# A change to a kernel

A Trainium2 kernel in Tile for eight cores. Each change is traced through the code before it is run; then its result is given, and at the end why.

## The inputs

From the reference program:

~~~python
D_MODEL = 1024
BATCH = 1
SEQ = 512
DEPTH = 1
N_HEADS_A = 8
HEAD_DIM = 64
N_KV_GROUPS = 2
Q_PER_GROUP = N_HEADS_A // N_KV_GROUPS
D_ATTN = N_HEADS_A * HEAD_DIM
D_KV = N_KV_GROUPS * HEAD_DIM
CMP_BLOCK = 32
CMP_STRIDE = 16
CMP_HIDDEN = 256
SLC_BLOCK = 64
N_SELECT = 16
N_LOCAL = 2
WINDOW = 512
Q_CHUNK = 128
ATTN_SCALE = HEAD_DIM ** -0.5
NEG = -1e30
FORCE_SCORE = 1e4
D_RNN = D_MODEL
N_RNN_BLOCKS = 16
RNN_BLOCK = D_RNN // N_RNN_BLOCKS
CONV_WIDTH = 4
LRU_C = 8.0
D_FF = 4 * D_MODEL
EPS = 1e-6
IN_SIZES = (D_ATTN, D_KV, D_KV, D_KV, D_KV, D_KV, D_KV, N_HEADS_A * 3, D_RNN, D_RNN, D_MODEL, D_MODEL)
IN_SPLITS = tuple(int(v) for v in np.cumsum(IN_SIZES)[:-1])
D_IN = int(sum(IN_SIZES))
kernel_name = "hybrid_nsa_rglru_gated_block"
~~~

The reference program's inputs, by name, type and shape, before any split over the cores:

~~~text
x: bfloat16 [1, 512, 1024]
norm1_w: bfloat16 [1, 1024]
w_in: bfloat16 [1, 1024, 5400]
cmp_pos_k: bfloat16 [1, 32, 64]
cmp_pos_v: bfloat16 [1, 32, 64]
cmp_k_w1: bfloat16 [1, 2048, 256]
cmp_k_w2: bfloat16 [1, 256, 64]
cmp_v_w1: bfloat16 [1, 2048, 256]
cmp_v_w2: bfloat16 [1, 256, 64]
conv_w: bfloat16 [1, 4, 1024]
conv_b: bfloat16 [1, 1024]
lru_w_a: bfloat16 [1, 16, 64, 64]
lru_b_a: bfloat16 [1, 1024]
lru_w_i: bfloat16 [1, 16, 64, 64]
lru_b_i: bfloat16 [1, 1024]
lru_lambda: bfloat16 [1, 1024]
w_up_attn: bfloat16 [1, 512, 1024]
w_up_rnn: bfloat16 [1, 1024, 1024]
w_out: bfloat16 [1, 1024, 1024]
norm2_w: bfloat16 [1, 1024]
mlp_w1: bfloat16 [1, 1024, 4096]
mlp_w2: bfloat16 [1, 4096, 1024]
final_norm_w: bfloat16 [1024]
~~~

## The kernel

This version passes the check below.

~~~python
from contextlib import ExitStack
import concourse.bass as bass
import concourse.tile as tile
from concourse import mybir
ALL = ("core_a", "core_b", "hbm")
BF = mybir.dt.bfloat16
F32 = mybir.dt.float32
AF = mybir.ActivationFunctionType
OP = mybir.AluOpType
AX = mybir.AxisListType
NEG = -1e30
EPS = 1e-6
GROUPS = [list(range(8))]
def input_shard_spec():
    return {
        "conv_w": (None, None, ALL),
        "conv_b": (None, ALL),
        "lru_w_a": (None, ALL, None, None),
        "lru_b_a": (None, ALL),
        "lru_w_i": (None, ALL, None, None),
        "lru_b_i": (None, ALL),
        "lru_lambda": (None, ALL),
        "cmp_k_w1": (None, None, ("core_b", "hbm")),
        "cmp_v_w1": (None, None, ("core_b", "hbm")),
        "w_up_attn": (None, None, ALL),
        "w_up_rnn": (None, None, ALL),
        "mlp_w1": (None, None, ALL),
        "mlp_w2": (None, ALL, None),
    }
def kernel(tc, ins, outs):
    nc = tc.nc
    x, out = ins["x"][0], outs[0][0]
    w_in = ins["w_in"][0]
    pid = nc.sync.partition_id()
    grp = pid // 4
    ET = mybir.EngineType
    ordered = {ET.PE, ET.DVE, ET.Activation, ET.Pool, ET.SP}
    with tc.sbuf_pool(name="sb", bufs=1) as sb, tc.psum_pool(name="ps", bufs=1) as psp, tc.manual_schedule(engines=ordered), ExitStack() as stack:
        def T(name, shape, dt=BF, tag=None):
            return sb.tile(shape, dt, name=name, tag=tag or name)
        nbuf = {"z": 3, "s": 3, "o": 2}
        def ps(tag, shape=(128, 512), dt=F32):
            return psp.tile(list(shape), dt, name=tag, tag=tag, bufs=nbuf[tag])
        mm = nc.tensor.matmul
        act = nc.scalar.activation
        vts = nc.vector.tensor_scalar
        vtt = nc.vector.tensor_tensor
        stt = nc.vector.scalar_tensor_tensor
        nc.scalar.preload_act_table_set("natural_log_exp_and_others")
        ident = T("ident", [128, 128])
        nc.gpsimd.memset(ident[:], 1.0)
        nc.gpsimd.affine_select(ident[:], ident[:], pattern=[[-1, 128]], compare_op=OP.is_equal, fill=0.0, base=0, channel_multiplier=1)
        epsc = T("epsc", [128, 1], F32)
        nc.vector.memset(epsc[:], EPS)
        tiny = T("tiny", [128, 1], F32)
        nc.vector.memset(tiny[:], 1e-36)
        kvA = T("kvA", [64, 8, 512])
        hgA = T("hgA", [128, 8, 32])
        rnA = [T(f"rnA{c}", [128, 8, 256]) for c in range(2)]
        attA = [T(f"attA{c}", [128, 8, 128]) for c in range(2)]
        mgA = [T(f"mgA{c}", [128, 8, 32]) for c in range(2)]
        x2A = [T(f"x2A{c}", [128, 8, 256]) for c in range(2)]
        yA = [[T("yA0", [128, 8, 256])], [T(f"yA1{h}", [128, 8, 128]) for h in range(2)]]
        oA = [T("oA0", [128, 8, 256])] + [T(f"oA1{h}", [64, 8, 256]) for h in range(2)]
        landing = [t[:] for t in (kvA, hgA, *rnA, *attA, *mgA, *x2A, *yA[0], *yA[1], *oA)]
        cc = stack.enter_context(tc.collective(replica_groups=GROUPS, shared_outs=landing, sems=len(landing)))
        sems = iter(cc.sems)
        def exchange(dst, src, **pattern):
            recv = next(sems)
            inc = cc.remote_dma_broadcast_einops(dst, src, remote_sem=recv, **pattern)
            cc.wait_inc(recv, inc, acquire=[dst])
        GATHER = dict(repeat="R p f -> S p R f")
        SCATTER = dict(rearrange="R p S f -> S p R f")
        xt = T("xt", [128, 4, 1024], tag="B")
        for i in range(4):
            nc.sync.dma_start(out=xt[:, i, :], in_=x[i * 128:(i + 1) * 128, :])
        vecn = T("vecn", [8, 128])
        nc.scalar.dma_start(out=vecn[:], in_=ins["norm1_w"][0].rearrange("(a b) -> a b", b=128))
        vecs = T("vecs", [16, 128])
        for i, t in enumerate((ins["norm2_w"][0], ins["final_norm_w"][:])):
            nc.scalar.dma_start(out=vecs[8 * i:8 * i + 8, :], in_=t.rearrange("(a b) -> a b", b=128))
        vecb = T("vecb", [32, 136])
        nc.gpsimd.dma_start(out=vecb[0:4, 0:128], in_=ins["conv_w"][0])
        for i, k in enumerate(("conv_b", "lru_b_a", "lru_b_i", "lru_lambda")):
            nc.gpsimd.dma_start(out=vecb[4 + i:5 + i, 0:128], in_=ins[k][:, :])
        pos = T("pos", [32, 128])
        nc.gpsimd.dma_start(out=pos[:, 0:64], in_=ins["cmp_pos_k"][0])
        nc.gpsimd.dma_start(out=pos[:, 64:128], in_=ins["cmp_pos_v"][0])
        def wload(dst, col, n, j0=0, j1=8):
            nc.sync.dma_start(out=dst[:, j0:j1], in_=w_in[128 * j0:128 * j1, bass.ds(col, n)].rearrange("(j p) c -> p j c", p=128))
        wqk = T("wqk", [128, 8, 2, 64])
        wload(wqk[:, :, 1, :], pid * 128 - grp * 448 + 768, 64)
        wload(wqk[:, :, 0, :], pid * 64, 64)
        wxr = T("wxr", [128, 8, 128])
        wload(wxr[:], pid * 128 + 1304, 128)
        wc = T("wc", [128, 8, 2, 64])
        wload(wc[:, :, 0, :], grp * 64 + 512, 64)
        wload(wc[:, :, 1, :], grp * 64 + 640, 64)
        cw1 = T("cw1", [128, 32, 64])
        wgr = T("wgr", [128, 8, 128])
        for lo, k in ((0, "cmp_k_w1"), (64, "cmp_v_w1")):
            nc.sync.dma_start(out=cw1[lo:lo + 64, :, :], in_=ins[k][0].rearrange("(a d) h -> d a h", d=64))
            if lo == 0:
                wload(wgr[:], pid * 128 + 2328, 128)
        wg3 = T("wg3", [128, 8, 3])
        wga = T("wga", [128, 8, 128])
        wgb = T("wgb", [128, 8, 128])
        xo = T("xo", [64, 1024])
        wua = T("wua", [128, 8, 128])
        wua_src = ins["w_up_attn"][0].rearrange("(h d) c -> d h c", d=64)
        wur = T("wur", [128, 8, 128])
        wo = T("wo", [128, 8, 1024])
        w1 = T("w1", [128, 8, 512])
        w2 = T("w2", [128, 4, 1024])
        def gate(dst, src, eng=nc.gpsimd):
            eng.tensor_copy(dst, src)
        cw2k = T("cw2k", [128, 4, 128])
        cw2v = T("cw2v", [128, 4, 64])
        wa = T("wa", [128, 128])
        wi = T("wi", [128, 128])
        nc.vector.memset(wa[:], 0.0)
        nc.vector.memset(wi[:], 0.0)
        nc.vector.memset(cw2k[:], 0.0)
        nc.vector.memset(cw2v[:], 0.0)
        for t, k in ((wa, "lru_w_a"), (wi, "lru_w_i")):
            nc.gpsimd.dma_start(out=t[0:64, 0:64], in_=ins[k][0, 0])
            nc.gpsimd.dma_start(out=t[64:128, 64:128], in_=ins[k][0, 1])
        nc.gpsimd.dma_start(out=cw2k[0:64, :, 0:64], in_=ins["cmp_k_w2"][0].rearrange("(j p) c -> p j c", p=64))
        nc.gpsimd.dma_start(out=cw2v[64:128, :, :], in_=ins["cmp_v_w2"][0].rearrange("(j p) c -> p j c", p=64))
        onesd = T("onesd", [128, 128])
        nc.vector.memset(onesd[:], 1.0 / 1024.0)
        g4 = (nc.vector.partition_id() // 4) * 4
        xr = T("xr", [128, 515])
        nc.vector.memset(xr[:, 0:3], 0.0)
        hg = T("hg", [128, 32])
        nc.vector.memset(hg[:], 0.0)
        kcT = T("kcT", [128, 32])
        qsc = T("qsc", [128, 1], F32)
        nc.vector.memset(qsc[0:64, :], 0.125)
        nc.vector.memset(qsc[64:128, :], 1.0)
        pC = T("pC", [128, 4, 32])
        nc.vector.memset(pC[:], 0.0)
        vecp = ps("o", [128, 24], BF)
        nc.tensor.transpose(vecp[:, 0:8], vecn[:], ident[0:8, 0:8])
        vec = T("vec", [128, 24], F32)
        nc.vector.tensor_copy(vec[:, 0:8], vecp[:, 0:8])
        n1w, n2w, fw = vec[:, 0:8], vec[:, 8:16], vec[:, 16:24]
        junk = T("junk", [128, 1024], tag="gel")
        ssq = T("ssq", [128, 4], F32)
        msq = T("msq", [128, 4], F32)
        rstd = T("rstd", [128, 4], F32)
        rhi, rlo = T("rhi", [128, 4]), T("rlo", [128, 4])
        xnT = T("xnT", [128, 8, 512])
        for h in range(2):
            for i in (2 * h, 2 * h + 1):
                act(junk[:], xt[:, i, :], AF.Square, accum_out=ssq[:, i:i + 1])
            if h == 1:
                act(msq[:], ssq[:], AF.Ln, scale=1.0 / 1024.0, bias=epsc[:])
                act(rstd[:], msq[:], AF.Exp, scale=-0.5)
            for j2 in range(4):
                tp = ps("z" if j2 % 2 else "s", [128, 2, 256], BF)
                for e in range(2):
                    for i in range(2):
                        j = 2 * j2 + e
                        nc.tensor.transpose(tp[:, e, i * 128:(i + 1) * 128], xt[:, 2 * h + i, j * 128:(j + 1) * 128], ident[:])
                for e in range(2):
                    j = 2 * j2 + e
                    d = xnT[:, j, 256 * h:256 * h + 256]
                    if e == 1 and h == 1 and j2 >= 2:
                        act(d, tp[:, e, :], AF.Copy, scale=n1w[:, j:j + 1])
                    else:
                        nc.vector.tensor_scalar_mul(d, tp[:, e, :], n1w[:, j:j + 1])
                if h == 1 and j2 == 2:
                    nc.vector.tensor_copy(rhi[:], rstd[:])
                    vtt(rlo[:], rstd[:], rhi[:], op=OP.subtract)
        rb = T("rb", [128, 512], F32)
        def row_broadcast():
            rbp = ps("s")
            for i in range(4):
                for n, r in enumerate((rhi, rlo)):
                    mm(rbp[:, 128 * i:128 * i + 128], lhsT=r[:, i:i + 1].to_broadcast([128, 128]), rhs=ident[:], start=(n == 0), stop=(n == 1))
            nc.scalar.copy(rb[:], rbp[:])
        def proj(lhs, tag="z"):
            p = ps(tag)
            for j in range(8):
                mm(p[:], lhsT=lhs(j), rhs=xnT[:, j, :], start=(j == 0), stop=(j == 7))
            return p
        qkp = ps("z")
        for h in range(2):
            for j in range(8):
                mm(qkp[:, 256 * h:256 * h + 256], lhsT=wqk[:, j, :, :], rhs=xnT[:, j, 256 * h:256 * h + 256], start=(j == 0), stop=(j == 7))
            if h == 0:
                vecq = ps("s", [128, 80], BF)
                nc.tensor.transpose(vecq[:, 0:8], vecb[0:8, 0:128], ident[0:8, 0:8])
                nc.tensor.transpose(vecq[:, 32:64], pos[:], ident[0:32, 0:32])
                nc.tensor.transpose(vecq[:, 64:80], vecs[:], ident[0:16, 0:16])
                row_broadcast()
        vecc = T("vecc", [128, 8], F32)
        nc.vector.tensor_copy(vecc[:], vecq[:, 0:8])
        posT = T("posT", [128, 32])
        nc.vector.tensor_copy(posT[:], vecq[:, 32:64])
        nc.vector.tensor_copy(vec[:, 8:24], vecq[:, 64:80])
        cvw, cvb, ba, bi, lam = vecc[:, 0:4], vecc[:, 4:5], vecc[:, 5:6], vecc[:, 6:7], vecc[:, 7:8]
        sp8 = T("sp8", [128, 6], F32)
        nc.vector.tensor_scalar_mul(sp8[:, 0:1], lam, -1.0)
        vtt(sp8[:, 1:2], lam, sp8[:, 0:1], op=OP.min)
        act(sp8[:, 2:3], sp8[:, 1:2], AF.Exp)
        act(sp8[:, 3:4], sp8[:, 2:3], AF.Ln, bias=1.0)
        nc.scalar.preload_act_table_set("gelu_apprx_tanh_and_others")
        cvd = T("cvd", [128, 4, 128])
        for i in range(4):
            nc.gpsimd.tensor_scalar_mul(cvd[:, i, :], ident[:], cvw[:, i:i + 1])
        qT = T("qT", [128, 512])
        stt(qT[:], in0=qkp[:], scalar=qsc[:, 0:1], in1=rb[:], op0=OP.mult, op1=OP.mult)
        exchange(kvA[:], qT[64:128, :], **GATHER)
        gate(wga[:, 0, 0:1], qT[:, 0:1])
        wload(wga[:], pid * 128 + 3352, 128)
        wload(wgb[:], pid * 128 + 4376, 128)
        wload(wg3[:], pid * 3 + 1280, 3)
        nc.sync.dma_start(out=wua[0:64, :, :], in_=wua_src)
        def load_wur(q):
            nc.sync.dma_start(out=wur[:, 4 * q:4 * q + 4, :], in_=ins["w_up_rnn"][0, 512 * q:512 * q + 512, :].rearrange("(j p) c -> p j c", p=128))
        load_wur(0)
        xrp = proj(lambda j: wxr[:, j, :])
        stt(sp8[:, 4:5], in0=sp8[:, 0:1], scalar=0.0, in1=sp8[:, 3:4], op0=OP.max, op1=OP.add)
        nc.vector.tensor_scalar_mul(sp8[:, 5:6], sp8[:, 4:5], -4.0)
        nc.vector.tensor_scalar_mul(sp8[:, 4:5], sp8[:, 4:5], 4.0)
        cpos, cneg = sp8[:, 4:5], sp8[:, 5:6]
        hb = T("hb", [128, 2], F32)
        nc.vector.tensor_scalar_mul(hb[:, 0:1], ba, 0.5)
        nc.vector.tensor_scalar_mul(hb[:, 1:2], bi, 0.5)
        vtt(xr[:, 3:515], xrp[:], rb[:], op=OP.mult)
        cp = proj(lambda j: wc[:, j, :, :])
        xcp = ps("z")
        for i in range(4):
            mm(xcp[:], lhsT=cvd[:, i, :], rhs=xr[:, i:i + 512], start=(i == 0), stop=(i == 3))
        kcvc = T("kcvc", [128, 512])
        vtt(kcvc[:], cp[:], rb[:], op=OP.mult)
        xcb = T("xcb", [128, 512])
        act(xcb[:], xcp[:], AF.Identity, bias=cvb)
        kT = [T("ks", [128, 512]), T("kw", [128, 512])]
        vaug = T("vaug", [128, 4, 2, 64])
        hgl = T("hgl", [128, 4, 32])
        vcaug = T("vcaug", [32, 64])
        nc.gpsimd.memset(kT[0][64:128, :], 0.0)
        nc.gpsimd.memset(kT[1][64:128, :], 0.0)
        mk = T("mk", [128, 128])
        nc.gpsimd.memset(mk[:], 0.0)
        nc.gpsimd.affine_select(mk[:], mk[:], pattern=[[-1, 128]], compare_op=OP.is_ge, fill=NEG, base=0, channel_multiplier=1)
        mkc = T("mkc", [128, 4, 31])
        nc.gpsimd.memset(mkc[:], 0.0)
        nc.gpsimd.affine_select(mkc[:], mkc[:], pattern=[[128, 4], [-16, 31]], compare_op=OP.is_ge, fill=NEG, base=-31, channel_multiplier=1)
        def load_kb(hf):
            vtt(kb[:, :, hf * 16:hf * 16 + 16],
                kcvc[:, hf * 16:hf * 16 + 496].rearrange("p (n s) -> p n s", s=16),
                posT[:, hf * 16:hf * 16 + 16].unsqueeze(1).to_broadcast([128, 31, 16]), op=OP.add)
        def load_wo(q, n):
            nc.sync.dma_start(out=wo[:, q:q + n, :], in_=ins["w_out"][0, 128 * q:128 * (q + n), :].rearrange("(j p) c -> p j c", p=128))
        def load_w1(q, n):
            nc.sync.dma_start(out=w1[:, q:q + n, :], in_=ins["mlp_w1"][0, 128 * q:128 * (q + n), :].rearrange("(j p) c -> p j c", p=128))
        def load_w2(q):
            nc.sync.dma_start(out=w2[:, 2 * q:2 * q + 2, :], in_=ins["mlp_w2"][0, 256 * q:256 * q + 256, :].rearrange("(j p) c -> p j c", p=128))
        kb = T("kb", [128, 31, 32])
        vd = T("vd", [128, 512])
        load_kb(0)
        load_kb(1)
        tr, ti_ = T("tr", [128, 512], F32), T("ti", [128, 512], F32)
        u, av, bv = T("u", [128, 512], F32), T("av", [128, 512], F32), T("bv", [128, 512], F32)
        gr, gel = T("gr", [128, 512], F32), T("gel", [128, 512], F32)
        gas, gbs = T("gas", [128, 512], F32), T("gbs", [128, 512], F32)
        grp_ = ps("z")
        def proj_gr(j0, j1):
            for j in range(j0, j1):
                mm(grp_[:], lhsT=wgr[:, j, :], rhs=xnT[:, j, :], start=(j == 0), stop=(j == 7))
        proj_gr(0, 4)
        rp, ip = ps("z"), ps("z")
        mm(rp[:], lhsT=wa[:], rhs=xcb[:], start=True, stop=True)
        mm(ip[:], lhsT=wi[:], rhs=xcb[:], start=True, stop=True)
        proj_gr(4, 8)
        hk, hv = ps("o", [128, 31]), ps("o", [128, 31])
        for a in range(32):
            for t, lo in ((hk, 0), (hv, 64)):
                mm(t[lo:lo + 64, :], lhsT=cw1[lo:lo + 64, a, :], rhs=kb[lo:lo + 64, :, a], start=(a == 0), stop=(a == 31), tile_position=(lo, lo))
        act(tr[:], rp[:], AF.Tanh, scale=0.5, bias=hb[:, 0:1])
        act(ti_[:], ip[:], AF.Tanh, scale=0.5, bias=hb[:, 1:2])
        act(u[:], tr[:], AF.Tanh, scale=cpos, bias=cpos)
        for a in range(2):
            nc.vector.tensor_copy(vd[64 * a:64 * a + 64, :], kvA[:, bass.ds(g4 + 2 * a + 1, 1), :].squeeze(1))
        for a in range(2):
            nc.vector.tensor_copy(kT[a][0:64, :], kvA[:, bass.ds(g4 + 2 * a, 1), :].squeeze(1))
        dfw = T("dfw", [128, 8, 128])
        vtp = ps("s", [128, 4, 128], BF)
        for i in range(4):
            nc.tensor.transpose(vtp[:, i, :], vd[:, 128 * i:128 * i + 128], ident[:])
        vtt(gr[:], grp_[:], rb[:], op=OP.mult)
        act(gel[:], gr[:], AF.Gelu_apprx_tanh)
        act(hg[0:64, 0:31], hk[0:64, :], AF.Gelu_apprx_tanh)
        act(hg[64:128, 0:31], hv[64:128, :], AF.Gelu_apprx_tanh)
        exchange(hgA[:], hg[:], **GATHER)
        gate(wur[:, 4, 0:1], hg[:, 0:1])
        load_wur(1)
        for c in range(2):
            nc.sync.dma_start(out=xo[32 * c:32 * c + 32, :], in_=x[bass.ds(pid * 32 + 256 * c, 32), :])
        load_wo(0, 2)
        load_wo(2, 2)
        nc.scalar.preload_act_table_set("natural_log_exp_and_others")
        nc.vector.tensor_copy(vaug[:], vtp[:].rearrange("p i (a d) -> p i a d", a=2))
        negm = T("negm", [128, 3, 4])
        scm = T("scm", [128, 4, 31], F32)
        attT = [T("attT0", [128, 128]), T("attT1", [128, 128])]
        dsum = T("dsum", [128, 3, 4], F32)
        sfac = T("sfac", [128, 3, 4], F32)
        gt = T("gt", [128, 4, 3], F32)
        raw, prob, pT = {}, {}, {}
        def row_scores(a, qis):
            sp = ps("s")
            off = 0
            for qi in qis:
                nk = 128 * (qi + 1)
                v = sp[:, off:off + nk]
                mm(v, lhsT=qT[:, qi * 128:(qi + 1) * 128], rhs=kT[a][:, 0:nk], start=True, stop=False)
                mm(v[:, nk - 128:nk], lhsT=ident[:], rhs=mk[:], start=False, stop=True)
                nc.vector.tensor_reduce(negm[:, a, qi:qi + 1], v, axis=AX.X, op=OP.max, negate=True)
                raw[a, qi] = v
                off += nk
        def row_exp(a, qi):
            prob[a, qi] = T(f"p{a}{qi}", [128, 128 * (qi + 1)])
            act(prob[a, qi][:], raw[a, qi], AF.Exp, bias=negm[:, a, qi:qi + 1], accum_out=dsum[:, 1 + a, qi:qi + 1])
        def weights(g0, g1, q0, q1):
            v = sfac[:, g0:g1, q0:q1]
            stt(v, in0=gt[:, q0:q1, g0:g1].rearrange("p i g -> p g i"), scalar=1.0, in1=dsum[:, g0:g1, q0:q1], op0=OP.add, op1=OP.mult)
            nc.vector.reciprocal(v, v)
        dg = {}
        def diag(g, qi, eng=nc.vector):
            dg[g, qi] = T(f"dg{g}{qi}", [128, 128])
            eng.tensor_scalar_mul(dg[g, qi][:], ident[:], sfac[:, g, qi:qi + 1])
        def transposed(a, qis, copy):
            n = sum(qi + 1 for qi in qis)
            tp = ps("s", [128, 128 * n])
            t = T(f"pT{a}{qis[0]}", [128, 128 * n])
            off = 0
            for qi in qis:
                for kb in range(qi + 1):
                    mm(tp[:, off:off + 128], lhsT=prob[a, qi][:, kb * 128:kb * 128 + 128], rhs=dg[1 + a, qi][:], start=True, stop=True)
                    pT[a, qi, kb] = t[:, off:off + 128]
                    off += 128
            copy(t[:], tp[:])
        def transposed_cmp(c, copy):
            tp = ps("s", [32, 256])
            t = T(f"pTc{c}", [32, 256])
            for i in range(2):
                mm(tp[:, 128 * i:128 * i + 128], lhsT=pC[:, 2 * c + i, :], rhs=dg[0, 2 * c + i][:], start=True, stop=True)
                pT[2, 2 * c + i] = t[:, 128 * i:128 * i + 128]
            copy(t[:], tp[:])
        def values(c):
            atp = ps("o", [128, 128])
            for i in range(2):
                qi = 2 * c + i
                o = atp[64 * i:64 * i + 64, :]
                pos_ = dict(tile_position=(0, 64 * i))
                for a in range(2):
                    for kb in range(qi + 1):
                        mm(o, lhsT=vaug[:, kb, a, :], rhs=pT[a, qi, kb], start=(a == 0 and kb == 0), stop=False, **pos_)
                mm(o, lhsT=vcaug[:], rhs=pT[2, qi], start=False, stop=True, **pos_)
            nc.vector.tensor_copy(attT[c][:], atp[:])
            exchange(attA[c][:], attT[c][:], **GATHER)
        row_scores(0, (0, 1))
        row_scores(1, (0, 1))
        gp = ps("z", [128, 4, 4])
        for i in range(4):
            for j in range(8):
                mm(gp[:, i, 0:3], lhsT=xnT[:, j, i * 128:(i + 1) * 128], rhs=wg3[:, j, :], start=(j == 0), stop=(j == 7))
        vtt(gt[:], gp[:, :, 0:3], rstd[:].unsqueeze(2).to_broadcast([128, 4, 3]), op=OP.mult)
        nc.vector.tensor_scalar_max(gt[:], gt[:], -80.0)
        nc.vector.tensor_copy(hgl[:], hgA[:, bass.ds(g4, 4), :])
        kcp = ps("o", [128, 32])
        vcp = ps("o", [32, 64])
        for i in range(4):
            mm(kcp[:], lhsT=cw2k[:, i, :], rhs=hgl[:, i, :], start=(i == 0), stop=(i == 3))
        for i in range(4):
            mm(vcp[:], lhsT=hgl[:, i, :], rhs=cw2v[:, i, :], start=(i == 0), stop=(i == 3))
        nc.vector.tensor_copy(kcT[:], kcp[:])
        nc.vector.tensor_copy(vcaug[:], vcp[:])
        hs = T("hs", [128, 512], F32)
        rnT = [T("rnT0", [128, 256]), T("rnT1", [128, 256])]
        def decay(c):
            sl = slice(256 * c, 256 * c + 256)
            act(av[:, sl], tr[:, sl], AF.Exp, scale=cneg, bias=cneg)
            act(bv[:, sl], av[:, sl], AF.Square)
        def drive(c):
            sl = slice(256 * c, 256 * c + 256)
            stt(u[:, sl], in0=bv[:, sl], scalar=1.0, in1=u[:, sl], op0=OP.add, op1=OP.mult)
        def root(c):
            sl = slice(256 * c, 256 * c + 256)
            act(bv[:, sl], u[:, sl], AF.Ln, scale=0.25, bias=tiny[:])
            act(bv[:, sl], bv[:, sl], AF.Exp, scale=0.5)
        def recur(c):
            sl = slice(256 * c, 256 * c + 256)
            vtt(bv[:, sl], bv[:, sl], ti_[:, sl], op=OP.mult)
            nc.vector.tensor_tensor_scan(hs[:, sl], av[:, sl], bv[:, sl], 0.0 if c == 0 else hs[:, 255:256], op0=OP.mult, op1=OP.add)
        def recur_out(c):
            sl = slice(256 * c, 256 * c + 256)
            vtt(rnT[c][:], hs[:, sl], gel[:, sl], op=OP.mult)
            exchange(rnA[c][:], rnT[c][:], **GATHER)
        m1, m2 = T("m1", [128, 512], F32), T("m2", [128, 512], F32)
        mg = [T(f"mg{c}", [128, 8, 32]) for c in range(2)]
        uprs = {}
        def up_rnn(c):
            uprs[c] = ps("z", [128, 256])
            for j in range(8):
                mm(uprs[c][:], lhsT=wur[:, j, :], rhs=rnA[c][:, j, :], start=(j == 0), stop=(j == 7))
        def up(c):
            t0 = 256 * c
            ups = [ps("s", [128, 128]), ps("s", [128, 128])]
            for h in range(8):
                for b in range(2):
                    mm(ups[b][:], lhsT=wua[64 * b:64 * b + 64, h, :], rhs=attA[c][64 * b:64 * b + 64, h, :], start=(h == 0), stop=(h == 7))
            stt(m2[:, t0:t0 + 256], in0=gbs[:, t0:t0 + 256], scalar=1.0, in1=uprs[c][:], op0=OP.add, op1=OP.mult)
            for b in range(2):
                s = slice(t0 + 128 * b, t0 + 128 * b + 128)
                stt(m1[:, s], in0=gas[:, s], scalar=1.0, in1=ups[b][:], op0=OP.add, op1=OP.mult)
            vtt(mg[c][:].rearrange("p s t -> p (s t)"), m1[:, t0:t0 + 256], m2[:, t0:t0 + 256], op=OP.add)
            exchange(mgA[c][:], mg[c][:], **SCATTER)
            if c == 0:
                gate(w1[:, 0, 0:1], mg[0][:, 0, 0:1], nc.vector)
                for q in (0, 4):
                    load_w1(q, 4)
        decay(0)
        drive(0)
        act(gt[:], gt[:], AF.Exp, scale=-1.0)
        row_exp(0, 0)
        row_exp(0, 1)
        nc.gpsimd.tensor_scalar_add(ti_[:], ti_[:], 1.0)
        nc.gpsimd.tensor_tensor(ti_[:], ti_[:], xcb[:], op=OP.mult)
        nc.gpsimd.tensor_copy(wua[64:128, :, :], wua[0:64, :, :])
        root(0)
        row_exp(1, 0)
        row_exp(1, 1)
        scp = ps("o", [128, 4, 32])
        for qi in range(4):
            mm(scp[:, qi, 0:31], lhsT=qT[:, qi * 128:(qi + 1) * 128], rhs=kcT[:, 0:31], start=True, stop=True)
        vtt(scm[:], scp[:, :, 0:31], mkc[:], op=OP.add)
        nc.vector.tensor_reduce(negm[:, 2, :], scm[:], axis=AX.X, op=OP.max, negate=True)
        nc.vector.tensor_scalar_min(negm[:, 2, :], negm[:, 2, :], 1e29)
        vtt(scm[:], scm[:], negm[:, 2, :].unsqueeze(2).to_broadcast([128, 4, 31]), op=OP.add)
        act(pC[:, :, 0:31], scm[:], AF.Exp)
        gap = ps("z")
        def proj_ga(j0, j1):
            for j in range(j0, j1):
                mm(gap[:], lhsT=wga[:, j, :], rhs=xnT[:, j, :], start=(j == 0), stop=(j == 7))
        proj_ga(0, 6)
        weights(1, 3, 0, 2)
        for a in range(2):
            for qi in range(2):
                diag(1 + a, qi)
        transposed(0, (0, 1), nc.scalar.copy)
        decay(1)
        transposed(1, (0, 1), nc.vector.tensor_copy)
        nc.vector.tensor_reduce(dsum[:, 0, :], pC[:], axis=AX.X, op=OP.add)
        nc.vector.tensor_scalar_max(dsum[:, 0, :], dsum[:, 0, :], 1e-20)
        weights(0, 1, 0, 4)
        diag(0, 0)
        diag(0, 1)
        proj_ga(6, 8)
        transposed_cmp(0, nc.vector.tensor_copy)
        recur(0)
        recur_out(0)
        gate(wo[:, 4, 0:1], rnT[0][:, 0:1])
        load_wo(4, 1)
        nc.scalar.preload_act_table_set("exp_and_others")
        gbp = ps("z")
        def proj_gb(j0, j1):
            for j in range(j0, j1):
                mm(gbp[:], lhsT=wgb[:, j, :], rhs=xnT[:, j, :], start=(j == 0), stop=(j == 7))
        proj_gb(0, 2)
        values(0)
        drive(1)
        proj_gb(2, 8)
        gate(wo[:, 5, 0:1], attT[0][:, 0:1], nc.vector)
        load_wo(5, 3)
        xop = ps("o", [128, 8, 64], BF)
        for j in range(8):
            nc.tensor.transpose(xop[:, j, :], xo[:, j * 128:(j + 1) * 128], ident[0:64, 0:64])
        xoT = T("xoT", [128, 8, 64], F32)
        vtt(gas[:], gap[:], rb[:], op=OP.mult)
        act(gas[:], gas[:], AF.Tanh, scale=0.5)
        vtt(gbs[:], gbp[:], rb[:], op=OP.mult)
        act(gbs[:], gbs[:], AF.Tanh, scale=0.5)
        nc.scalar.copy(xoT[:], xop[:])
        nc.scalar.preload_act_table_set("natural_log_exp_and_others")
        root(1)
        for d in range(8):
            nc.gpsimd.tensor_scalar_mul(dfw[:, d, :], ident[:], fw[:, d:d + 1])
        up_rnn(0)
        row_scores(0, (2,))
        up(0)
        row_exp(0, 2)
        for a, qi in ((0, 3), (1, 2), (1, 3)):
            row_scores(a, (qi,))
            row_exp(a, qi)
        x2b, x2 = [T(f"x2b{c}", [128, 256]) for c in range(2)], [T(f"x2{c}", [128, 8, 32], F32) for c in range(2)]
        ms2 = T("ms2", [128, 32], F32)
        dup = (1, 4)
        ep3 = [T(f"ep3{c}", [128, 32, n], F32) for c, n in enumerate(dup)]
        part = T("part", [128, 1], F32)
        nc.gpsimd.memset(part[:], 1.0 / 128.0)
        sq2 = [T(f"sq2{c}", [128, 8, 32]) for c in range(2)]
        def resid(c):
            x2p = ps("o", [128, 8, 32])
            for d in range(8):
                for j in range(8):
                    mm(x2p[:, d, :], lhsT=wo[:, j, d * 128:(d + 1) * 128], rhs=mgA[c][:, j, :], start=(j == 0), stop=(j == 7))
            stt(x2[c][:], in0=x2p[:], scalar=0.5, in1=xoT[:, :, 32 * c:32 * c + 32], op0=OP.mult, op1=OP.add)
            vtt(x2b[c][:].rearrange("p (d t) -> p d t", t=32), x2[c][:], n2w.unsqueeze(2).to_broadcast([128, 8, 32]), op=OP.mult)
            exchange(x2A[c][:], x2b[c][:], **GATHER)
            act(sq2[c][:], x2[c][:], AF.Square)
        def mean_square(c):
            msp = ps("o", [128, 32])
            for d in range(8):
                mm(msp[:], lhsT=onesd[:], rhs=sq2[c][:, d, :], start=(d == 0), stop=(d == 7))
            nc.vector.tensor_scalar_add(ms2[:], msp[:], EPS)
            many = ms2[:].unsqueeze(2).to_broadcast([128, 32, dup[c]])
            stt(ep3[c][:], in0=many, scalar=EPS, in1=many, op0=OP.mult, op1=OP.mult)
            vtt(x2[c][:], x2[c][:], ms2[:].unsqueeze(1).to_broadcast([128, 8, 32]), op=OP.mult)
        h2 = [[T(f"h2{i}{c}", [128, 256]) for i in range(4)] for c in range(2)]
        def mlp_up(c, i, between=None):
            x2v = x2A[c][:].rearrange("p r (d t) -> p d r t", t=32)
            hp = ps("z", [128, 256])
            for j in range(8):
                mm(hp[:], lhsT=w1[:, j, i * 128:(i + 1) * 128], rhs=x2v[:, j], start=(j == 0), stop=(j == 7))
            if between:
                between()
            rl = T(f"rl{c}{i}", [128, 256], F32, tag=("tr", "u")[i % 2])
            act(rl[:], hp[:], AF.Relu)
            vtt(h2[c][i][:], rl[:], rl[:], op=OP.mult)
        yins = {}
        def mlp_down(c, h, a=0, b=4):
            n = 32 if h is None else 16
            t0 = 0 if h is None else 16 * h
            if a == 0:
                yins[c, h] = T(f"yin{c}{h}", [128, 8, 8 * n], tag=("B", "D")[c] if h is None else f"yin{h}")
            yin = yins[c, h]
            def rows(yp, d2, i):
                rhs = h2[c][i][:].rearrange("p (r t) -> p r t", t=32)[:, :, t0:t0 + n]
                for e in range(2):
                    d = 2 * d2 + e
                    mm(yp[:, e, :], lhsT=w2[:, i, d * 128:(d + 1) * 128], rhs=rhs, start=(i == 0 and e == 0), stop=(i == 3 and e == 1))
            def evacuate(yp, d2):
                src = yp[:].rearrange("p e (s t) -> p s e t", t=n)
                dst = yin[:].rearrange("p s (d t) -> p s d t", t=n)[:, :, 2 * d2:2 * d2 + 2, :]
                if d2 % 2 == 0:
                    nc.vector.tensor_copy(dst, src)
                else:
                    nc.scalar.copy(dst, src)
            early = {}
            if a == 0 and h != 1:
                for d2 in range(min(b, 2)):
                    early[d2] = ps("s", [128, 2, 8 * n])
                    for i in range(3):
                        rows(early[d2], d2, i)
            for d2 in range(a, b):
                yp = early.get(d2) or ps("s", [128, 2, 8 * n])
                for i in range(3 if d2 in early else 0, 4):
                    rows(yp, d2, i)
                evacuate(yp, d2)
            if b == 4:
                exchange(yA[c][h or 0][:], yin[:], **SCATTER)
        x3 = T("x3", [128, 8, 32])
        x3z = [T(f"x3z{h}", [128, 516]) for h in range(2)]
        for h in range(2):
            nc.gpsimd.memset(x3z[h][:], 0.0)
        x3s = [T(f"x3s{h}", [128, 8, 16]) for h in range(2)]
        sq3 = T("sq3", [128, 8, 32])
        sq3z = [T(f"sq3z{h}", [128, 8, 16, 4]) for h in range(2)]
        ysum = T("ysum", [128, 8, 32], F32)
        ob = [T("ob0", [128, 256])] + [T(f"ob1{h}", [64, 256]) for h in range(2)]
        s4 = T("s4", [128, 4, 128], F32)
        def final_sum0(b):
            ys = ysum[:].rearrange("p d t -> p (d t)")
            if b == 0:
                nc.vector.tensor_reduce(ys[:, 0:128], yA[0][0][:, :, 0:128].rearrange("p r f -> p f r"), axis=AX.X, op=OP.add)
                add = nc.gpsimd.tensor_tensor
                add(s4[:], yA[0][0][:, 0:4, 128:256], yA[0][0][:, 4:8, 128:256], op=OP.add)
                add(s4[:, 0:2], s4[:, 0:2], s4[:, 2:4], op=OP.add)
                add(ys[:, 128:256], s4[:, 0], s4[:, 1], op=OP.add)
            else:
                vtt(x3[:], ysum[:], x2[0][:], op=OP.add)
                act(sq3[:], x3[:], AF.Square)
        def final_sum1(h):
            ysp = ps("o", [128, 8, 16])
            for r in range(8):
                mm(ysp[:].rearrange("p d t -> p (d t)"), lhsT=ident[:], rhs=yA[1][h][:, r, :], start=(r == 0), stop=(r == 7))
            spread = x3z[h][:].rearrange("p (j s) -> p j s", s=129)[:, :, 0:128].rearrange("p j (e t k) -> p j e t k", e=2, k=4)[:, :, :, :, 0]
            vtt(x3s[h][:], ysp[:], x2[1][:, :, 16 * h:16 * h + 16], op=OP.add)
            act(sq3z[h][:], x3s[h][:].unsqueeze(3).to_broadcast([128, 8, 16, 4]), AF.Square)
            nc.vector.tensor_copy(spread, x3s[h][:].rearrange("p (j e) t -> p j e t", e=2))
        def rms(name, stp):
            s3 = T(name, [stp.shape[0], 2], F32)
            act(s3[:, 0:1], stp[:], AF.Ln)
            act(s3[:, 1:2], s3[:, 0:1], AF.Exp, scale=-0.5)
            return s3
        def normalize(o, opp, s3):
            nc.vector.tensor_scalar_mul(o[:], opp[:].rearrange("p a b -> p (a b)"), s3[:, 1:2])
        def final0():
            stp = ps("s", [128, 1])
            for j in range(4):
                q = slice(32 * j, 32 * j + 32)
                mm(stp[q, :], lhsT=ep3[0][:, :, 0], rhs=part[:], start=True, stop=False, tile_position=(0, 32 * j))
                for d in range(8):
                    mm(stp[q, :], lhsT=sq3[:, d, :], rhs=onesd[:, 0:1], start=False, stop=(d == 7), tile_position=(0, 32 * j))
            opp = ps("o", [128, 2, 128])
            for d in range(8):
                j = d // 2
                mm(opp[32 * j:32 * j + 32, d % 2, :], lhsT=x3[:, d, :], rhs=dfw[:, d, :], start=True, stop=True, tile_position=(0, 32 * j))
            normalize(ob[0], opp, rms("s30", stp))
            exchange(oA[0][:], ob[0][:], **GATHER)
        def store0():
            nc.vector.tensor_copy(oA[0][:, 0, 0:1], oA[0][:, 0, 0:1])
            dst = out[0:256, :].rearrange("(r t) (j f) -> j t r f", t=32, f=256)
            for j in range(4):
                nc.sync.dma_start(out=dst[j], in_=oA[0][32 * j:32 * j + 32])
        def final1(h):
            opp = ps("o", [64, 2, 128])
            for e in range(2):
                for j in range(4):
                    d = 2 * j + e
                    mm(opp[:, e, :], lhsT=x3z[h][:, 64 * d:64 * d + 64], rhs=dfw[:, d, :], start=(j == 0), stop=(j == 3))
            stp = ps("s", [64, 1])
            mm(stp[:], lhsT=ep3[1][:, 16 * h:16 * h + 16, :], rhs=part[:], start=True, stop=False)
            for d in range(8):
                mm(stp[:], lhsT=sq3z[h][:, d, :, :], rhs=onesd[:, 0:1], start=False, stop=(d == 7))
            return opp, rms(f"s31{h}", stp)
        def store1(h, opp, s3):
            normalize(ob[1 + h], opp, s3)
            exchange(oA[1 + h][:], ob[1 + h][:], **GATHER)
            nc.sync.dma_start(out=out[256:512, :].rearrange("(r g t) (j f) -> g (t j) r f", g=2, t=16, f=256)[h], in_=oA[1 + h][:])
        weights(1, 3, 2, 4)
        for qi in (2, 3):
            for g in (1, 2):
                diag(g, qi)
        for qi in (2, 3):
            diag(0, qi, nc.gpsimd)
        resid(0)
        transposed_cmp(1, nc.scalar.copy)
        transposed(0, (2,), nc.scalar.copy)
        transposed(0, (3,), nc.vector.tensor_copy)
        transposed(1, (2,), nc.scalar.copy)
        transposed(1, (3,), nc.vector.tensor_copy)
        values(1)
        recur(1)
        recur_out(1)
        gate(w2[:, 0, 0:1], rnT[1][:, 0:1])
        load_w2(0)
        mlp_up(0, 0)
        gate(w2[:, 2, 0:1], attT[1][:, 0:1])
        load_w2(1)
        mlp_up(0, 1)
        up_rnn(1)
        mlp_up(0, 2, lambda: up(1))
        mlp_up(0, 3)
        mean_square(0)
        mlp_down(0, None, 0, 1)
        resid(1)
        mlp_down(0, None, 1, 4)
        mean_square(1)
        mlp_up(1, 0)
        mlp_up(1, 1)
        final_sum0(0)
        mlp_up(1, 2)
        mlp_up(1, 3)
        final_sum0(1)
        mlp_down(1, 0, 0, 2)
        final0()
        mlp_down(1, 0, 2, 4)
        mlp_down(1, 1)
        store0()
        final_sum1(0)
        o10 = final1(0)
        final_sum1(1)
        store1(0, *o10)
        store1(1, *final1(1))
~~~

## The check

Each version is built for the chip and then run in the instruction-level simulator with its race detector on. The run must end, and the outputs must be finite and agree with the reference within bounds. A version can fail by a data race, a semaphore race, a deadlock, NaN or inf, wrong values, a read of memory that it has not written, or a refusal by the build. The simulator fills memory that was never written with NaN and refuses most reads of bytes that still belong to an earlier tile. Tile gives a tile its slot at its first write; tiles of one tag take their slots in the order in which the code first writes them, while other ready work may be reordered; a deadlock over slots is found when the kernel is built.

## Change 1, to the kernel above

~~~diff
--- before.py
+++ after.py
@@ -305,6 +305,27 @@
         load_wo(2, 2)
         nc.scalar.preload_act_table_set("natural_log_exp_and_others")
         nc.vector.tensor_copy(vaug[:], vtp[:].rearrange("p i (a d) -> p i a d", a=2))
+        hs = T("hs", [128, 512], F32)
+        rnT = [T("rnT0", [128, 256]), T("rnT1", [128, 256])]
+        def decay(c):
+            sl = slice(256 * c, 256 * c + 256)
+            act(av[:, sl], tr[:, sl], AF.Exp, scale=cneg, bias=cneg)
+            act(bv[:, sl], av[:, sl], AF.Square)
+        def drive(c):
+            sl = slice(256 * c, 256 * c + 256)
+            stt(u[:, sl], in0=bv[:, sl], scalar=1.0, in1=u[:, sl], op0=OP.add, op1=OP.mult)
+        def root(c):
+            sl = slice(256 * c, 256 * c + 256)
+            act(bv[:, sl], u[:, sl], AF.Ln, scale=0.25, bias=tiny[:])
+            act(bv[:, sl], bv[:, sl], AF.Exp, scale=0.5)
+        def recur(c):
+            sl = slice(256 * c, 256 * c + 256)
+            vtt(bv[:, sl], bv[:, sl], ti_[:, sl], op=OP.mult)
+            nc.vector.tensor_tensor_scan(hs[:, sl], av[:, sl], bv[:, sl], 0.0 if c == 0 else hs[:, 255:256], op0=OP.mult, op1=OP.add)
+        def recur_out(c):
+            sl = slice(256 * c, 256 * c + 256)
+            vtt(rnT[c][:], hs[:, sl], gel[:, sl], op=OP.mult)
+            exchange(rnA[c][:], rnT[c][:], **GATHER)
         negm = T("negm", [128, 3, 4])
         scm = T("scm", [128, 4, 31], F32)
         attT = [T("attT0", [128, 128]), T("attT1", [128, 128])]
@@ -320,15 +341,16 @@
                 v = sp[:, off:off + nk]
                 mm(v, lhsT=qT[:, qi * 128:(qi + 1) * 128], rhs=kT[a][:, 0:nk], start=True, stop=False)
                 mm(v[:, nk - 128:nk], lhsT=ident[:], rhs=mk[:], start=False, stop=True)
-                nc.vector.tensor_reduce(negm[:, a, qi:qi + 1], v, axis=AX.X, op=OP.max, negate=True)
                 raw[a, qi] = v
                 off += nk
+            for qi in qis:
+                nc.vector.tensor_reduce(negm[:, a, qi:qi + 1], raw[a, qi], axis=AX.X, op=OP.max, negate=True)
         def row_exp(a, qi):
             prob[a, qi] = T(f"p{a}{qi}", [128, 128 * (qi + 1)])
             act(prob[a, qi][:], raw[a, qi], AF.Exp, bias=negm[:, a, qi:qi + 1], accum_out=dsum[:, 1 + a, qi:qi + 1])
         def weights(g0, g1, q0, q1):
             v = sfac[:, g0:g1, q0:q1]
-            stt(v, in0=gt[:, q0:q1, g0:g1].rearrange("p i g -> p g i"), scalar=1.0, in1=dsum[:, g0:g1, q0:q1], op0=OP.add, op1=OP.mult)
+            stt(v, in0=dsum[:, g0:g1, q0:q1], scalar=1e-20, in1=gt[:, q0:q1, g0:g1].rearrange("p i g -> p g i"), op0=OP.max, op1=OP.mult)
             nc.vector.reciprocal(v, v)
         dg = {}
         def diag(g, qi, eng=nc.vector):
@@ -349,7 +371,7 @@
             tp = ps("s", [32, 256])
             t = T(f"pTc{c}", [32, 256])
             for i in range(2):
-                mm(tp[:, 128 * i:128 * i + 128], lhsT=pC[:, 2 * c + i, :], rhs=dg[0, 2 * c + i][:], start=True, stop=True)
+                mm(tp[:, 128 * i:128 * i + 128], lhsT=pC[:, 2 * c + i, :], rhs=ident[:], start=True, stop=True)
                 pT[2, 2 * c + i] = t[:, 128 * i:128 * i + 128]
             copy(t[:], tp[:])
         def values(c):
@@ -372,6 +394,8 @@
                 mm(gp[:, i, 0:3], lhsT=xnT[:, j, i * 128:(i + 1) * 128], rhs=wg3[:, j, :], start=(j == 0), stop=(j == 7))
         vtt(gt[:], gp[:, :, 0:3], rstd[:].unsqueeze(2).to_broadcast([128, 4, 3]), op=OP.mult)
         nc.vector.tensor_scalar_max(gt[:], gt[:], -80.0)
+        act(gt[:], gt[:], AF.Exp, scale=-1.0)
+        decay(0)
         nc.vector.tensor_copy(hgl[:], hgA[:, bass.ds(g4, 4), :])
         kcp = ps("o", [128, 32])
         vcp = ps("o", [32, 64])
@@ -380,28 +404,9 @@
         for i in range(4):
             mm(vcp[:], lhsT=hgl[:, i, :], rhs=cw2v[:, i, :], start=(i == 0), stop=(i == 3))
         nc.vector.tensor_copy(kcT[:], kcp[:])
+        drive(0)
+        nc.vector.tensor_scalar_add(gt[:], gt[:], 1.0)
         nc.vector.tensor_copy(vcaug[:], vcp[:])
-        hs = T("hs", [128, 512], F32)
-        rnT = [T("rnT0", [128, 256]), T("rnT1", [128, 256])]
-        def decay(c):
-            sl = slice(256 * c, 256 * c + 256)
-            act(av[:, sl], tr[:, sl], AF.Exp, scale=cneg, bias=cneg)
-            act(bv[:, sl], av[:, sl], AF.Square)
-        def drive(c):
-            sl = slice(256 * c, 256 * c + 256)
-            stt(u[:, sl], in0=bv[:, sl], scalar=1.0, in1=u[:, sl], op0=OP.add, op1=OP.mult)
-        def root(c):
-            sl = slice(256 * c, 256 * c + 256)
-            act(bv[:, sl], u[:, sl], AF.Ln, scale=0.25, bias=tiny[:])
-            act(bv[:, sl], bv[:, sl], AF.Exp, scale=0.5)
-        def recur(c):
-            sl = slice(256 * c, 256 * c + 256)
-            vtt(bv[:, sl], bv[:, sl], ti_[:, sl], op=OP.mult)
-            nc.vector.tensor_tensor_scan(hs[:, sl], av[:, sl], bv[:, sl], 0.0 if c == 0 else hs[:, 255:256], op0=OP.mult, op1=OP.add)
-        def recur_out(c):
-            sl = slice(256 * c, 256 * c + 256)
-            vtt(rnT[c][:], hs[:, sl], gel[:, sl], op=OP.mult)
-            exchange(rnA[c][:], rnT[c][:], **GATHER)
         m1, m2 = T("m1", [128, 512], F32), T("m2", [128, 512], F32)
         mg = [T(f"mg{c}", [128, 8, 32]) for c in range(2)]
         uprs = {}
@@ -411,89 +416,79 @@
                 mm(uprs[c][:], lhsT=wur[:, j, :], rhs=rnA[c][:, j, :], start=(j == 0), stop=(j == 7))
         def up(c):
             t0 = 256 * c
-            ups = [ps("s", [128, 128]), ps("s", [128, 128])]
+            ups = ps("s", [128, 2, 128])
             for h in range(8):
                 for b in range(2):
-                    mm(ups[b][:], lhsT=wua[64 * b:64 * b + 64, h, :], rhs=attA[c][64 * b:64 * b + 64, h, :], start=(h == 0), stop=(h == 7))
+                    mm(ups[:, b, :], lhsT=wua[64 * b:64 * b + 64, h, :], rhs=attA[c][64 * b:64 * b + 64, h, :], start=(h == 0 and b == 0), stop=(h == 7 and b == 1))
             stt(m2[:, t0:t0 + 256], in0=gbs[:, t0:t0 + 256], scalar=1.0, in1=uprs[c][:], op0=OP.add, op1=OP.mult)
-            for b in range(2):
-                s = slice(t0 + 128 * b, t0 + 128 * b + 128)
-                stt(m1[:, s], in0=gas[:, s], scalar=1.0, in1=ups[b][:], op0=OP.add, op1=OP.mult)
+            stt(m1[:, t0:t0 + 256], in0=gas[:, t0:t0 + 256], scalar=1.0, in1=ups[:].rearrange("p b t -> p (b t)"), op0=OP.add, op1=OP.mult)
             vtt(mg[c][:].rearrange("p s t -> p (s t)"), m1[:, t0:t0 + 256], m2[:, t0:t0 + 256], op=OP.add)
             exchange(mgA[c][:], mg[c][:], **SCATTER)
             if c == 0:
                 gate(w1[:, 0, 0:1], mg[0][:, 0, 0:1], nc.vector)
                 for q in (0, 4):
                     load_w1(q, 4)
-        decay(0)
-        drive(0)
-        act(gt[:], gt[:], AF.Exp, scale=-1.0)
-        row_exp(0, 0)
-        row_exp(0, 1)
-        nc.gpsimd.tensor_scalar_add(ti_[:], ti_[:], 1.0)
-        nc.gpsimd.tensor_tensor(ti_[:], ti_[:], xcb[:], op=OP.mult)
-        nc.gpsimd.tensor_copy(wua[64:128, :, :], wua[0:64, :, :])
-        root(0)
-        row_exp(1, 0)
-        row_exp(1, 1)
         scp = ps("o", [128, 4, 32])
         for qi in range(4):
             mm(scp[:, qi, 0:31], lhsT=qT[:, qi * 128:(qi + 1) * 128], rhs=kcT[:, 0:31], start=True, stop=True)
-        vtt(scm[:], scp[:, :, 0:31], mkc[:], op=OP.add)
-        nc.vector.tensor_reduce(negm[:, 2, :], scm[:], axis=AX.X, op=OP.max, negate=True)
-        nc.vector.tensor_scalar_min(negm[:, 2, :], negm[:, 2, :], 1e29)
-        vtt(scm[:], scm[:], negm[:, 2, :].unsqueeze(2).to_broadcast([128, 4, 31]), op=OP.add)
-        act(pC[:, :, 0:31], scm[:], AF.Exp)
         gap = ps("z")
         def proj_ga(j0, j1):
             for j in range(j0, j1):
                 mm(gap[:], lhsT=wga[:, j, :], rhs=xnT[:, j, :], start=(j == 0), stop=(j == 7))
         proj_ga(0, 6)
+        nc.gpsimd.tensor_scalar_add(ti_[:], ti_[:], 1.0)
+        nc.gpsimd.tensor_tensor(ti_[:], ti_[:], xcb[:], op=OP.mult)
+        nc.gpsimd.tensor_copy(wua[64:128, :, :], wua[0:64, :, :])
+        row_exp(0, 0)
+        row_exp(0, 1)
+        row_exp(1, 0)
+        row_exp(1, 1)
+        root(0)
+        vtt(scm[:], scp[:, :, 0:31], mkc[:], op=OP.add)
+        nc.vector.tensor_reduce(negm[:, 2, :], scm[:], axis=AX.X, op=OP.max, negate=True)
+        nc.vector.tensor_scalar_min(negm[:, 2, :], negm[:, 2, :], 1e29)
+        vtt(scm[:], scm[:], negm[:, 2, :].unsqueeze(2).to_broadcast([128, 4, 31]), op=OP.add)
+        act(scm[:], scm[:], AF.Exp)
         weights(1, 3, 0, 2)
         for a in range(2):
             for qi in range(2):
                 diag(1 + a, qi)
+        nc.vector.tensor_reduce(dsum[:, 0, :], scm[:], axis=AX.X, op=OP.add)
+        weights(0, 1, 0, 4)
+        vtt(pC[:, :, 0:31], scm[:], sfac[:, 0, :].unsqueeze(2).to_broadcast([128, 4, 31]), op=OP.mult)
         transposed(0, (0, 1), nc.scalar.copy)
+        transposed(1, (0, 1), nc.vector.tensor_copy)
+        transposed_cmp(0, nc.scalar.copy)
         decay(1)
-        transposed(1, (0, 1), nc.vector.tensor_copy)
-        nc.vector.tensor_reduce(dsum[:, 0, :], pC[:], axis=AX.X, op=OP.add)
-        nc.vector.tensor_scalar_max(dsum[:, 0, :], dsum[:, 0, :], 1e-20)
-        weights(0, 1, 0, 4)
-        diag(0, 0)
-        diag(0, 1)
+        nc.scalar.preload_act_table_set("exp_and_others")
         proj_ga(6, 8)
-        transposed_cmp(0, nc.vector.tensor_copy)
         recur(0)
         recur_out(0)
         gate(wo[:, 4, 0:1], rnT[0][:, 0:1])
         load_wo(4, 1)
-        nc.scalar.preload_act_table_set("exp_and_others")
-        gbp = ps("z")
-        def proj_gb(j0, j1):
-            for j in range(j0, j1):
-                mm(gbp[:], lhsT=wgb[:, j, :], rhs=xnT[:, j, :], start=(j == 0), stop=(j == 7))
-        proj_gb(0, 2)
         values(0)
         drive(1)
-        proj_gb(2, 8)
+        gbp = ps("z")
+        for j in range(8):
+            mm(gbp[:], lhsT=wgb[:, j, :], rhs=xnT[:, j, :], start=(j == 0), stop=(j == 7))
         gate(wo[:, 5, 0:1], attT[0][:, 0:1], nc.vector)
         load_wo(5, 3)
-        xop = ps("o", [128, 8, 64], BF)
-        for j in range(8):
-            nc.tensor.transpose(xop[:, j, :], xo[:, j * 128:(j + 1) * 128], ident[0:64, 0:64])
-        xoT = T("xoT", [128, 8, 64], F32)
         vtt(gas[:], gap[:], rb[:], op=OP.mult)
         act(gas[:], gas[:], AF.Tanh, scale=0.5)
         vtt(gbs[:], gbp[:], rb[:], op=OP.mult)
         act(gbs[:], gbs[:], AF.Tanh, scale=0.5)
-        nc.scalar.copy(xoT[:], xop[:])
         nc.scalar.preload_act_table_set("natural_log_exp_and_others")
         root(1)
         for d in range(8):
             nc.gpsimd.tensor_scalar_mul(dfw[:, d, :], ident[:], fw[:, d:d + 1])
         up_rnn(0)
+        up(0)
         row_scores(0, (2,))
-        up(0)
+        xop = ps("o", [128, 8, 64], BF)
+        for j in range(8):
+            nc.tensor.transpose(xop[:, j, :], xo[:, j * 128:(j + 1) * 128], ident[0:64, 0:64])
+        xoT = T("xoT", [128, 8, 64], F32)
+        nc.scalar.copy(xoT[:], xop[:])
         row_exp(0, 2)
         for a, qi in ((0, 3), (1, 2), (1, 3)):
             row_scores(a, (qi,))
@@ -634,13 +629,11 @@
             normalize(ob[1 + h], opp, s3)
             exchange(oA[1 + h][:], ob[1 + h][:], **GATHER)
             nc.sync.dma_start(out=out[256:512, :].rearrange("(r g t) (j f) -> g (t j) r f", g=2, t=16, f=256)[h], in_=oA[1 + h][:])
+        resid(0)
         weights(1, 3, 2, 4)
         for qi in (2, 3):
             for g in (1, 2):
                 diag(g, qi)
-        for qi in (2, 3):
-            diag(0, qi, nc.gpsimd)
-        resid(0)
         transposed_cmp(1, nc.scalar.copy)
         transposed(0, (2,), nc.scalar.copy)
         transposed(0, (3,), nc.vector.tensor_copy)
~~~

### Trace

1. The hunks in order.
 - `hs`, `rnT` and the functions `decay` to `recur_out` move up unchanged.
 - `row_scores` moves its max reductions after all its matmuls (tag "s", `negm`).
 - `weights` becomes `max(dsum, 1e-20) * gt`.
 - `transposed_cmp` multiplies by `ident` instead of `dg[0, ..]`.
 - `act(gt, Exp)`, `decay(0)` and `drive(0)` move up, and `gt` gets an in-place +1.
 - `up` puts two "s" tiles [128,128] into one tile [128,2,128] with one `start` and one `stop`.
 - The softmax block is reordered: `scm` gets the Exp in place, and `pC` gets the scaled result.
 - `gbp` becomes one loop.
 - `xop`/`xoT` (tag "o") move behind `up(0)` and `row_scores(0, (2,))`.
 - `resid(0)` moves before `weights(1, 3, 2, 4)`, and the `diag(0, 2..3)` calls go.

2. Moved definitions. `decay(0)` reads `tr` and `cneg`, written by the Tanh and the `sp8` operations long before, and writes `av`, `bv`. `drive(0)` reads `bv` and `u`; `u` comes from `act(u[:], tr[:], AF.Tanh, ...)`. Every name is defined above its first call. The natural-log set, which holds Exp, is preloaded before. Tile carries the ScalarE to VectorE dependencies. This closes.

3. `row_scores(0, (0, 1))`: `qi=0` writes columns 0:128, and `qi=1` writes 128:384. Each has its own `start=True`. Does the second start harm the first? It clears written-bits over the bank, but the first group has already ended, and its data stays. The reductions then read 0:128 and 128:384. `raw[a, qi]` is set before the second loop. It closes, for (0,3) too: 512 columns are exactly one bank.

4. `gt` and `weights`. `gt = exp(-z)` with z at least -80, so at most about 5.5e34, then `nc.vector.tensor_scalar_add(gt[:], gt[:], 1.0)`. That precedes the first `weights` on VectorE. With `dsum` at most 512 the product is about 3e37, below the fp32 maximum. A fully masked compressed row has `scm` near -9e29, Exp gives 0, `dsum` is 0, the floor gives 1e-20, and the reciprocal is at most 1e20, times 0 gives 0. No NaN arises. Old and new weights are the same product.

5. `pC`. `pC[:, :, 0:31]` is written by `vtt(... scm, sfac[:, 0, :] ...)` for all four `qi`; column 31 keeps the early memset. `sfac[:, 0, 0:4]` is written by `weights(0, 1, 0, 4)` just before. `transposed_cmp(0)` and `(1)` use pC rows 0 to 3 with `ident`, so pT equals the transposed scaled weights. `dg[0, ..]` has no remaining reader. Dtypes of both matmul operands are bf16. This closes.

6. Slots of "s" (three). The order is `vtp`, scores 0, scores 1, `transposed(0)` (waits for the `vaug` copy), `transposed(1)` (waits for `row_exp(0, *)`), `transposed_cmp(0)` (waits for `row_exp(1, *)`). ScalarE issues the four `row_exp` calls before `root(0)`, `act(scm)` and the copies, and none of them waits for a later transpose. Next come `ups`, scores (0,2), (0,3), then (1,2), which waits for the `m1` stt, and (1,3), which waits for `row_exp(0, 2)`. On ScalarE `xoT` precedes `row_exp(0, 2)`; it needs the `xop` transposes, which TensorE issues before scores (0,3). No cycle.

7. Slots of "o" (two): `kcp`, `vcp`, `scp`, `atp(0)`, `xop`, `x2p`, `atp(1)`. `xop` waits for the `scm` add, `x2p` for the `attT[0]` copy, `atp(1)` for the `xoT` copy. All come earlier in program order. Slots of "z": `gp`, `gap`, `gbp`, `uprs[0]`, whose slot `gp` left when `gt` was read. No cycle.

8. `resid(0)` ahead of the weights: its stt reads `xoT`, copied earlier, and its matmuls wait for `mgA[0]`, sent in `up(0)`. VectorE holds the later diags behind that stt, but nothing `resid(0)` needs from any core lies behind them: `mg[0]` is formed before it on each core. It only costs time.

9. `up(0)`. The tile is 2*128*4 = 1024 bytes, padded to one bank. The loop goes:
 - h=0, b=0: `lhsT=wua[0:64]`, `rhs=attA[0][0:64]`, output columns 0:128, start.
 - h=0, b=1: `wua[64:128]`, `attA[0][64:128]`, output columns 128:256, no start.
 - h=1, b=0: rows 0:64 again, and so on to h=7, b=1 with stop.

 Are the written-bits right? The single start clears the whole bank over all four quadrants. The b=1 matmul then finds its columns clear and overwrites; later ones add. In issue order the numbers are right.

10. Is the simultaneous access allowed? The contraction is 64 rows, at partitions 0 and 64, so the operands lie in different row groups of the array: tiles (0,0) and (64,0), each 128 columns wide. The Trainium skill's TensorE page says row-tiled matmuls run concurrently in distinct row groups, about 4 ns apart in start. Its PSUM page says different row tiles may not access the same PSUM bank at the same time, that the hardware does not arbitrate, and that two such writes into one bank and quadrant raise PSUM_COLLISION.

11. Does anything order the two? Tile orders pairs on different engines; two TensorE instructions get queue order only, which does not suffice across row tiles. No wait, no data dependency and no full-array matmul stands between b=0 and b=1. In the old lines `ups = [ps("s", [128, 128]), ps("s", [128, 128])]` gave each row tile its own bank. Now both write all 128 partitions of one bank, at disjoint columns, which does not help since the collision goes by bank and quadrant. All 16 matmuls of each `up` alternate this way. The finding stands.

12. Other row-tiled pairs for comparison: `hk` and `hv` sit in two "o" tiles, two banks; `values` uses column tiles at rows from 0, different quadrants. No other changed place mixes row tiles in a bank.

13. Readers of the merged tile: `ups[:].rearrange("p b t -> p (b t)")` is 256 contiguous columns, matching `m1` and `gas`; it is the only PSUM input of that stt. This is legal.

14. Weighing: slots, values and operands close. What remains is the bank conflict of steps 9 to 11, met in `up(0)`, present on every core and on any schedule, as the PE order is fixed. Forecast: a race report for the PSUM bank shared by two row tiles. The remaining doubt is whether the detector models concurrency between row tiles; without it the values would be right.

Verdict before the run: it fails with a data race (chance of passing: 14 in 100).

### Result

The version failed with a data race.

~~~text
concourse.bass_interp.WorkerRaceCondition: Worker process crashed during simulation: 3 (exit code 1), 4 (exit code 1), 5 (exit code 1), 6 (exit code 1), 7 (exit code 1), 8 (exit code 1)
Worker 3 raised bass_rust.PsumBankConflict: PSUM bank conflict (core 2): PE WRITE(s_705) and the earlier PE WRITE(s_705) both use PSUM bank 2, partitions 0-31, and nothing orders them: the earlier instruction is PE instruction #502 and engine PE is only synchronized with PE instructions through #468. PSUM collision: two Tensor Engine matmuls from different row tiles (stationary operands at SBUF partitions 0 and 64, tiling mode 64x128) write the same PSUM bank quadrant (partitions 0-127 and 0-127) without ordering. The PE array runs different row tiles of one tiling mode concurrently; on trn2 t [cut]
Prior Instruction I-706 :  PE Matmult wait:S[DMAHOSTGEN0_88]>=32 out=[dt.float32@s_705_set:[[256, 128], [1, 128]]] in=[dt.bfloat16@attA0_116_set:[[1024, 64], [1, 128]], dt.bfloat16@wua_167_set:[[1024, 64], [1, 128]]] start_tensor_calc=True stop_tensor_calc=False tile_size=(64, 128) tile_position=(0, 0) ldweights=False  layer=timed_kernel
Current Instruction I-707 :  PE Matmult out=[dt.float32@s_705_set+128:[[256, 128], [1, 128]]] in=[dt.bfloat16@attA0_116_set+65536:[[1024, 64], [1, 128]], dt.bfloat16@wua_167_set+65536:[[1024, 64], [1, 128]]] start_tensor_calc=False stop_tensor_calc=False tile_size=(64, 128) tile_position=(64, 0) ldweights=False  layer=timed_kernel
Prior Instruction Traceback:
File "kernel.py", line 485, in kernel
up(0)
File "kernel.py", line 422, in up
mm(ups[:, b, :], lhsT=wua[64 * b:64 * b + 64, h, :], rhs=attA[c][64 * b:64 * b + 64, h, :], start=(h == 0 and b == 0), stop=(h == 7 and b == 1))
~~~

## Trying a fix

Step 11, with 9 and 10, found this: I-706 and I-707 are the `b=0` and `b=1` matmuls of `up(0)`, at SBUF partitions 0 and 64, both writing `s_705` in bank 2 unordered. Each row tile needs its own bank; three "s" buffers allow that.

~~~diff
--- before.py
+++ after.py
@@ -417,10 +417,12 @@
         def up(c):
             t0 = 256 * c
-            ups = ps("s", [128, 2, 128])
+            ups = [ps("s", [128, 128]), ps("s", [128, 128])]
             for h in range(8):
                 for b in range(2):
-                    mm(ups[:, b, :], lhsT=wua[64 * b:64 * b + 64, h, :], rhs=attA[c][64 * b:64 * b + 64, h, :], start=(h == 0 and b == 0), stop=(h == 7 and b == 1))
+                    mm(ups[b][:], lhsT=wua[64 * b:64 * b + 64, h, :], rhs=attA[c][64 * b:64 * b + 64, h, :], start=(h == 0), stop=(h == 7))
             stt(m2[:, t0:t0 + 256], in0=gbs[:, t0:t0 + 256], scalar=1.0, in1=uprs[c][:], op0=OP.add, op1=OP.mult)
-            stt(m1[:, t0:t0 + 256], in0=gas[:, t0:t0 + 256], scalar=1.0, in1=ups[:].rearrange("p b t -> p (b t)"), op0=OP.add, op1=OP.mult)
+            for b in range(2):
+                s = slice(t0 + 128 * b, t0 + 128 * b + 128)
+                stt(m1[:, s], in0=gas[:, s], scalar=1.0, in1=ups[b][:], op0=OP.add, op1=OP.mult)
             vtt(mg[c][:].rearrange("p s t -> p (s t)"), m1[:, t0:t0 + 256], m2[:, t0:t0 + 256], op=OP.add)
             exchange(mgA[c][:], mg[c][:], **SCATTER)
~~~

Two live tiles never share a bank, so the row tiles write apart, each with its own start. The new risk is one more "s" slot per `up`: scores (0,2) then wait for the `transposed_cmp(0)` copy, (0,3) and (1,2) for the two `m1` operations, and (1,3) for `row_exp(0, 2)`. All precede them in program order, so no cycle shows. A fault in the reordered softmax, hidden by the early stop, remains possible but unlikely. Chance of passing: 90 in 100.

The patched version passed the check.

The run confirms that the two row tiles now write separate banks and that the longer use of the "s" slots builds and completes; the patched version was not run on a chip. The patch cures the fault. It gives up only the merged tile of `up`, with its single `start`/`stop` pair and single `m1` operation; the shared function covers `up(1)` too. The other hunks passed together, and no run tested one alone.

## Why change 1 failed

The rule that decides the case stands in the skill's PSUM page: different row tiles must not write one bank and quadrant at the same time, and software has to keep them apart. Before the change, two "s" tiles, live together and so in two banks, protected these lines.

A chip would be harmed too: the PSUM page reports error 1004 measured for such writes at four or more fp32 columns per matmul, and these write 128. The failing version was not run on a chip.

The trace in hindsight. Steps 9 to 11 decided it, and they hold.

Two reasons are loose. Step 4 bounds `dsum` by 512, yet `negm` is a bf16 tile, so a rounded row maximum can let single exponentials pass 1 slightly; the product of about 3e37 still lies some twelvefold below the fp32 maximum. In step 7 `gp` gives up its slot when the `vtt` that writes `gt` has read it, not when `gt` is read.

The doubt in step 14, whether the detector models concurrency between row tiles, is settled: it reports exactly that. The patched version passes with the moved Exp, the `weights` rewrite, the scaled `pC` and the `resid(0)` move left in place, which supports steps 2 to 5, 7 and 8 in the simulator. Its "s" slot order is no longer the one listed in step 6, because `up` takes two "s" tiles again; the "o" order of step 7 stays.

No step rested on left-out lines.

To carry over. When a change merges PSUM tiles that matmuls from different row tiles write, check that no two of these writes that can run at the same time meet in one bank and quadrant: disjoint columns and TensorE queue order do not keep them apart. A PSUM tile for each row tile, as in the patch, is the simple way under Tile.
